# A change to a kernel

A Trainium2 kernel in raw Bass. Each change is traced through the code before it is run; then its result is given, and at the end why.

## The inputs

From the reference program:

~~~python
D_MODEL = 1024
BATCH = 1
SEQ = 1024
DEPTH = 1
DEC_BATCH = 8
DEC_SEQ = 1
PAST_LEN = 8192
PAGE_SIZE = 128
HG_DK = 64
HG_DV = 64
HG_HEADS = D_MODEL // 256
HG_KW = HG_HEADS * HG_DK
HG_WIDTH = HG_HEADS * HG_DV
HG_CHUNK = 16
MB_HEADDIM = 64
MB_HEADS = D_MODEL // 128
MB_DINNER = MB_HEADS * MB_HEADDIM
MB_GROUPS = 2
MB_DSTATE = 64
MB_CONV = 4
MB_CONV_DIM = MB_DINNER + 2 * MB_GROUPS * MB_DSTATE
MB_CHUNK = 128
RW_HEAD = 64
RW_HEADS = D_MODEL // 256
RW_WIDTH = RW_HEADS * RW_HEAD
RW_W_LORA = 32
RW_A_LORA = 32
RW_G_LORA = 64
RW_SHIFT_DIM = 3 * RW_WIDTH + RW_W_LORA + RW_A_LORA + RW_G_LORA
RW_GN_EPS = 64e-5
MIX_WIDTH = HG_WIDTH + MB_DINNER + RW_WIDTH
HG_IN = 2 * HG_KW + 2 * HG_WIDTH
MB_IN = MB_DINNER + MB_CONV_DIM + MB_HEADS
IN_DIM = HG_IN + MB_IN + RW_SHIFT_DIM
D_FF = ((8 * D_MODEL // 3 + 255) // 256) * 256
N_MOD = 6
RMS_EPS = 1e-6
kernel_name = "hymba_hgrn2_ssd_rwkv7_adaln_step"
~~~

The reference program's inputs, by name, type and shape:

~~~text
x_prompt: float32 [1, 1024, 1024]
x_sample: float32 [8, 1, 1024]
state_hgrn: float32 [1, 8, 4, 64, 64]
state_ssm: float32 [1, 8, 8, 64, 64]
state_conv: float32 [1, 8, 3, 768]
state_wkv: float32 [1, 8, 4, 64, 64]
state_shift: float32 [1, 8, 896]
c_prompt: float32 [1, 1024]
c_sample: float32 [8, 1024]
w_ada: float32 [1, 1024, 6144]
b_ada: float32 [1, 6144]
g_norm1: float32 [1, 1024]
w_in: float32 [1, 1024, 3208]
hg_lb_logits: float32 [1, 256]
hg_norm_g: float32 [1, 256]
mb_conv_w: float32 [1, 4, 768]
mb_conv_b: float32 [1, 768]
mb_dt_bias: float32 [1, 8]
mb_A_log: float32 [1, 8]
mb_D: float32 [1, 8]
mb_norm_g: float32 [1, 512]
rw_mu: float32 [1, 896]
rw_w0: float32 [1, 256]
rw_w2: float32 [1, 32, 256]
rw_a0: float32 [1, 256]
rw_a2: float32 [1, 32, 256]
rw_g2: float32 [1, 64, 256]
rw_k_k: float32 [1, 256]
rw_k_a: float32 [1, 256]
rw_r_k: float32 [1, 4, 64]
rw_ln_g: float32 [1, 256]
rw_ln_b: float32 [1, 256]
w_out: float32 [1, 1024, 1024]
g_norm2: float32 [1, 1024]
w_gate: float32 [1, 1024, 2816]
w_up: float32 [1, 1024, 2816]
w_down: float32 [1, 2816, 1024]
g_final: float32 [1024]
~~~

## The kernel

This version passes the check below. Parts that the changes do not touch are left out, as marked.

~~~python
from contextlib import ExitStack
import concourse.bass as bass
from concourse import mybir
F32 = mybir.dt.float32
F32R = mybir.dt.float32r
I32 = mybir.dt.int32
ALU = mybir.AluOpType
ACT = mybir.ActivationFunctionType
AX = mybir.AxisListType
P = 128
D = 1024
KT = D // P
SEQ = 1024
NS = 8
T = SEQ + NS
NCH = 3
CH = T // NCH
BLK = 128
NB = SEQ // BLK
# ... lines 20 to 26 left out
GROUPS = [6, 6, 5, 5]
# ... lines 28 to 51 left out
RW_DVE = ['mixed', 'squared', 'clamped', 'decays', 'operands', 'masked', 'inv0', 'inv1', 'inv2', 'inv3', 'inv4', 'inv5',
          'W1', 'U0', 'S0', 'U1', 'S1', 'o', 'centred', 'bonus', 'out']
# ... lines 54 to 64 stand in the diff
PRE_ACT = ['aexp', 'soft', 'dtexp', 'ed']
SMP_DVE = ['mixed', 'squared', 'clamped', 'vectors', 'state', 'o', 'centred', 'bonus', 'out']
# ... lines 67 to 74 left out
def step(steps, name, b=0):
    return b * len(steps) + steps.index(name) + 1
# ... lines 77 to 96 left out
def kernel_program(nc, ins, outs):
# ... lines 98 to 155 left out
    with ctx:
        def sem(name):
            return ctx.enter_context(nc.semaphore(name))
        lo = nc.sbuf_base
        hi = nc.sbuf_usable_end
        class Region:
            def __init__(self, base, limit):
                self.at, self.limit = -(-base // 64) * 64, limit
            def t(self, name, shape, dtype=F32):
                n = 4
                for s in shape[1:]:
                    n *= s
                self.at = -(-self.at // 32) * 32
                out = nc.alloc_sbuf_tensor_at(name, shape, dtype, offset=self.at)
                self.at += n
                assert self.at <= self.limit, (name, self.at, self.limit)
                return out
# ... lines 173 to 176 left out
        triu = keep.t("triu", [P, P])
# ... lines 178 to 193 left out
        h_end = hreg.at
# ... lines 195 to 197 left out
        MIX = p1.t("MIX", [P, KT, T])
        mix_end = p1.at
# ... lines 200 to 259 left out
        SWK = sreg.t("SWK", [P, 1024])
        SW1 = sreg.t("SW1", [P, 1024])
        SWV = Region(vz_at, ar_at).t("SWV", [P, 336])
        fin = Region(mx_at, vz_at)
        FST = fin.t("FST", [64, 2, P])
# ... lines 265 to 271 stand in the diff
        HF = r2.t("HF", [P, 2, BLK])
# ... lines 273 to 279 stand in the diff
        HAS = r2.t("HAS", [P, 2, 6, 2, 32])
# ... lines 281 to 283 left out
        HSH = r2.t("HSH", [P, 5, 2, 64])
# ... lines 285 to 291 stand in the diff
        CBM = r2.t("CBM", [P, 2, P])
        SEG = r2.t("SEG", [P, 8, P])
        MM = r2.t("MM", [P, 8, P])
        E2 = r2.t("E2", [P, 4, P])
        CE = r2.t("CE", [P, 4, P])
        STt = r2.t("STt", [P, 4, 64])
        YS = r2.t("YS", [P, 4, BLK])
        T4 = r2.t("T4", [P, 4, BLK])
        RM = r2.t("RM", [P, 2, BLK])
        DT = r2.t("DT", [P, 9, 8])
# ... lines 302 to 310 left out
        AEX = r2.t("AEX", [P, 8])
# ... lines 312 to 322 stand in the diff
        SO2 = r2b.t("SO2", [32, 64])
        STF = r2b.t("STF", [P, 2, P])
# ... lines 325 to 353 left out
        hgd = nc.dram_tensor("hgd", (6, P, T), F32, kind="Internal").ap()
        xbd = nc.dram_tensor("xbd", (6, P, T), F32, kind="Internal").ap()
        BK8 = [ctx.enter_context(nc.psum_tensor(f"bank{i}", [P, 512], F32)) for i in range(8)]
        def par(name, j=0, n=1):
            return PAR[:, COL[name] + j:COL[name] + j + n]
# ... lines 359 to 397 left out
        smp_dma = sem("smp_dma")
# ... lines 399 to 414 stand in the diff
        hs_dma = sem("hs_dma")
# ... lines 416 to 419 left out
        pre_dve = sem("pre_dve")
        pre_pe = sem("pre_pe")
        pre_act = sem("pre_act")
# ... lines 423 to 443 left out
        ms_dma2 = sem("ms_dma2")
# ... lines 445 to 451 stand in the diff
        pool_own = sem("pool_own")
        def linker(eng, own):
            count = [0]
            def link(ins):
                count[0] += 1
                ins.then_inc(own, 1)
                eng.wait_ge(own, count[0])
            return link
        def end_phase(eng, k, wait=True):
# ... lines 461 to 463 left out
        def smp(engine):
            counter, steps = {'dve': (smp_dve, SMP_DVE), 'pe': (smp_pe, SMP_PE), 'act': (smp_act, SMP_ACT)}[engine]
            def at(name):
# ... lines 467 to 470 left out
        def weight_view(u):
            kind, i = UNITS[u]
            if kind == 'down':
                g, d = i
                r0 = sum(GROUPS[:g]) * P
                src = w_down[0, r0:r0 + GROUPS[g] * P, d * P:(d + 1) * P]
            else:
# ... lines 478 to 480 left out
                src = w[0, :, c0 + i * P:c0 + (i + 1) * P]
# ... lines 482 to 548 left out
        PLAN1 += [('rws', s) for s in range(4)]
# ... lines 550 to 559 stand in the diff
        PLAN3 += [('mixsplit', c) for c in range(NCH)]
# ... lines 561 to 587 left out
        def _(pool):
# ... lines 589 to 662 left out
            def stage_out(q):
# ... lines 664 to 668 left out
                cols = slice(c * CH, (c + 1) * CH)
# ... lines 670 to 675 left out
            def rws(s):
                D_, T_, A_ = smp('dve'), smp('pe'), smp('act')
# ... lines 678 to 724 left out
            pool.dma_start(DTB[:, :], mb_dt_bias.broadcast_to([P, 8])).then_inc(pre_dma, 16)
# ... lines 726 to 750 stand in the diff
            g.memset(STt[:, :, :], 0.0).then_inc(pre_pool, 1)
            load_x(9, XTOK2)
            load_x(10, XTOK2)
            for what, arg in PLAN2:
# ... lines 755 to 765 stand in the diff
                        hs_dma, 16)
                    pool.wait_ge(hs_act, 3)
                    pool.dma_start(stok[:, 0:1024], STK[:, :]).then_inc(hs_dma, 16)
# ... lines 769 to 777 left out
                    pool.wait_ge(hs_dve, HS_DVE.index('state') + 1)
                    pool.dma_start(hg_s[0].rearrange("b h (r k) v -> (b h r) (k v)", r=4), SHG[:, :]).then_inc(
                        out_dma, 16)
                    pool.wait_ge(hs_dve, HS_DVE.index('osum') + 1)
# ... lines 782 to 836 left out
        def _(pe):
            mm = nc.tensor.matmul
            def turn(out, in_, n):
                return nc.tensor.transpose(out, in_, ident[0:n, 0:n])
# ... lines 841 to 855 left out
            def dense(q):
# ... lines 857 to 881 left out
                cols = slice(c * CH, (c + 1) * CH)
# ... lines 883 to 939 left out
            def rw(stage, b):
                def V(name):
                    return rw_dve, step(RW_DVE, name, b)
                def A(name):
                    return rw_act, step(RW_ACT, name, b)
# ... lines 945 to 1042 left out
            def rws(s):
                V, A = smp('dve'), smp('act')
# ... lines 1045 to 1086 left out
            H0, H1, H2, H3, M0, M1, M2, M3 = BK8
            def pre():
                pe.wait_ge(pre_dve, PRE_DVE.index('dta') + 1)
# ... lines 1090 to 1092 left out
            def hg(stage, b):
                def V(name):
# ... lines 1095 to 1102 stand in the diff
                    for j in range(2):
                        turn(H0[:, j * P:(j + 1) * P], HB[:, 4 + j, :], P)
                    for j in range(2):
                        last = turn(H0[:, (2 + j) * P:(3 + j) * P], HD[:, 5, j, :], P)
                    last.then_inc(hg_pe, 1)
# ... lines 1108 to 1116 left out
                    last.then_inc(hg_pe, 1)
                elif stage == 'state':
                    pe.wait_ge(*A('v'))
# ... lines 1120 to 1136 left out
                    last.then_inc(hg_pe, 1)
                elif stage == 'post':
                    pe.wait_ge(*V('squared'))
                    mm(H1[:, 0:2 * BLK], headsum[:, :], HT[:, :, :].rearrange("p j t -> p (j t)"), start=True,
                       stop=True).then_inc(hg_pe, 1)
                    pe.wait_ge(*V('out'))
                    turn_x(9 + b, XTOK2)
            def mb(stage, b):
                def V(name):
                    return mb_dve, step(MB_DVE, name, b)
# ... lines 1147 to 1162 stand in the diff
                    last.then_inc(mb_pe, 1)
                elif stage == 'prod':
                    pe.wait_ge(*V('m'))
                    pe.wait_ge(mb_pool, step(MB_POOL, 'ce', b))
# ... lines 1167 to 1173 left out
                    last.then_inc(mb_pe, 1)
# ... lines 1175 to 1177 left out
                    last.then_inc(mb_pe, 1)
                elif stage == 'post':
                    mb_norm_sum(A, mb_pe)
            def mb_norm_sum(A, s):
                pe.wait_ge(*A('squared'))
                for gr in range(2):
                    for t in range(2):
                        last = mm(M3[:, gr * P:(gr + 1) * P], ones[:, :], T4[:, 2 * gr + t, :], start=(t == 0),
                                  stop=(t == 1))
# ... lines 1187 to 1192 stand in the diff
                    last = turn((H2, H3)[i // 4][0:NS, (i % 4) * P:(i % 4 + 1) * P], src, P)
                last.then_inc(hs_pe, 1)
                pe.wait_ge(hs_dve, HS_DVE.index('opart') + 1)
# ... lines 1196 to 1200 left out
                pe.wait_ge(hs_dve, HS_DVE.index('squared') + 1)
# ... lines 1202 to 1211 stand in the diff
                    last = turn(M2[:, 8 * t:8 * t + 8], STOKEN[:, t * P:(t + 1) * P], NS)
# ... lines 1213 to 1219 left out
            for what, arg in PLAN2:
# ... lines 1221 to 1226 left out
                elif what == 'hgs':
                    pe.wait_ge(x_act, 9 + NB)
# ... lines 1229 to 1253 left out
        @block.scalar
# ... lines 1255 to 1260 stand in the diff
                nk = unit_k(u)
# ... lines 1262 to 1265 left out
            def bring_out(q):
# ... lines 1267 to 1271 left out
                cols = slice(c * CH, (c + 1) * CH)
# ... lines 1273 to 1286 left out
                if kind == 'ada':
                    a.activation(MOD[:, t, :], bank[:, 0:9], ACT.Identity, bias=par('b_ada', t)).then_inc(
# ... lines 1289 to 1291 left out
                elif kind in ('hgg', 'z'):
                    a.copy(MIX[:, t + (2 if kind == 'z' else 0), cols], bank[:, 0:CH]).then_inc(evac['act'], 1)
                else:
                    a.copy(STG[STAGED.index(q) % 2][:, 3:3 + CH], bank[:, 0:CH]).then_inc(evac['act'], 1)
            def x_half(i, dst):
# ... lines 1297 to 1300 left out
                a.copy(dst[:, 0:4, t0:t0 + n], BK8[b0][:, :].rearrange("p (k t) -> p k t", k=4)[:, :, 0:n]).then_inc(
# ... lines 1302 to 1307 stand in the diff
                    act.wait_ge(n_sum, n)
                a.activation((SQ, SQ2, SQ3)[n // 3][:, :, :], src[:, :, c * CH:(c + 1) * CH], ACT.Square).then_inc(
                    n_sq, 1)
            def norm_scale(n):
# ... lines 1312 to 1316 left out
                a.activation(rb[:, :], rb[:, :], ACT.Exp, scale=-0.5).then_inc(n_rs, 1)
            def norm_head(n):
# ... lines 1319 to 1324 stand in the diff
            a.copy(WDT[0][:, :, :], WDR[:, :, :]).then_inc(wdt_hi, 1)
# ... lines 1326 to 1352 left out
            def rw(stage, b):
                def V(name):
                    return rw_dve, step(RW_DVE, name, b)
# ... lines 1356 to 1365 stand in the diff
                elif stage == 'decay':
# ... lines 1367 to 1369 left out
                    a.activation(BM[:, :, :], BM[:, :, :], ACT.Exp).then_inc(rw_act, 1)
                elif stage == 'turn':
                    act.wait_ge(*T_('turned'))
# ... lines 1373 to 1385 left out
                    var_scale(BLK).then_inc(rw_act, 1)
# ... lines 1387 to 1396 stand in the diff
                    act.wait_ge(*V('vectors'))
                    a.activation(SG[:, 0:2, 0:NS], SG[:, 0:2, 0:NS], ACT.Exp).then_inc(smp_act, 1)
# ... lines 1399 to 1405 left out
            for what, arg in PLAN1:
# ... lines 1407 to 1412 left out
                elif what == 'rws':
# ... lines 1414 to 1423 stand in the diff
                link(a.activation(DTE[:, :, :], DTN[:, :, :], ACT.Exp))
                a.activation(DTE[:, :, :], DTE[:, :, :], ACT.Ln, bias=1.0).then_inc(pre_act, 1)
                act.wait_ge(pre_dve, PRE_DVE.index('dta') + 1)
                a.activation(DTE[:, :, :], DTA[:, :, :], ACT.Exp).then_inc(pre_act, 1)
                act.wait_ge(pre_dve, PRE_DVE.index('es') + 1)
                a.activation(ES[:, :, :], ES[:, :, :], ACT.Exp)
                a.activation(ED[:, :, :].rearrange("p b h -> p (b h)"), BK8[4][:, 64:128], ACT.Exp).then_inc(pre_act, 1)
            def soft(w):
                link(a.activation(HE[:, :, 0:w], HN[:, :, 0:w], ACT.Exp))
                return a.activation(HL[:, :, 0:w], HE[:, :, 0:w], ACT.Ln, bias=1.0)
# ... lines 1434 to 1437 left out
            def hg(stage, b):
                def V(name):
                    return hg_dve, step(HG_DVE, name, b)
# ... lines 1441 to 1454 stand in the diff
                    a.copy(HKT[:, :, :].rearrange("p j t -> p (j t)"), BK8[0][:, 256:512]).then_inc(hg_act, 1)
                    act.wait_ge(hg_act, step(HG_ACT, 'turned', b))
# ... lines 1457 to 1461 left out
                    last.then_inc(hg_act, 1)
                elif stage == 'post':
# ... lines 1464 to 1483 stand in the diff
                                            ACT.Exp)
                    last.then_inc(mb_act, 1)
                    act.wait_ge(*V('seg'))
                    a.activation(SEG[:, :, :], SEG[:, :, :], ACT.Exp).then_inc(mb_act, 1)
                elif stage == 'post':
                    act.wait_ge(*V('z'))
                    a.activation(T4[:, :, :], YS[:, :, :], ACT.Square).then_inc(mb_act, 1)
                    act.wait_ge(*T_('ssq'))
                    ssq_scale(BLK, BK8[7], RM, 256).then_inc(mb_act, 1)
            def hgs():
                act.wait_ge(hs_dve, HS_DVE.index('nabs') + 1)
                soft(NS).then_inc(hs_act, 1)
                act.wait_ge(hs_dve, HS_DVE.index('logf') + 1)
                a.activation(HE[:, :, 0:NS], HF[:, :, 0:NS], ACT.Exp)
                a.activation(HK[:, :, 0:NS], HK[:, :, 0:NS], ACT.Exp).then_inc(hs_act, 1)
# ... lines 1499 to 1504 left out
            def mbs():
# ... lines 1506 to 1508 left out
                act.wait_ge(ms_dve, MS_DVE.index('z') + 1)
                a.activation(T4[:, :, 0:NS], YS[:, :, 0:NS], ACT.Square).then_inc(ms_act, 1)
                act.wait_ge(ms_pe, 3)
                ssq_scale(NS, BK8[7], RM, 256).then_inc(ms_act, 1)
            for what, arg in PLAN2:
# ... lines 1514 to 1519 left out
                elif what == 'hgs':
# ... lines 1521 to 1527 stand in the diff
                u, c = QUANTA[UPS[n]]
# ... lines 1529 to 1531 left out
            for what, arg in PLAN3:
# ... lines 1533 to 1538 left out
                elif what == 'mixsplit':
                    cols = slice(arg * CH, (arg + 1) * CH)
                    a.copy(MHI[:, :, cols], MIX[:, :, cols]).then_inc(mix_hi, 1)
# ... lines 1542 to 1556 left out
        def _(dve):
# ... lines 1558 to 1634 left out
            def modulated(n, src, sh):
                c = n % 3
                cols = slice(c * CH, (c + 1) * CH)
# ... lines 1638 to 1668 left out
                v.tensor_copy(par('mb_D', 0, 4)[HP[hp]], DHEAD[HP[hp], hp:8:2])
# ... lines 1670 to 1725 left out
            def rw(stage, b):
                def V(name):
                    return rw_dve, step(RW_DVE, name, b)
                def T_(name):
                    return rw_pe, step(RW_PE, name, b)
                def A(name):
                    return rw_act, step(RW_ACT, name, b)
# ... lines 1733 to 1815 left out
            def rws(s):
                V, T_, A = smp('dve'), smp('pe'), smp('act')
# ... lines 1818 to 1829 left out
                elif s == 2:
                    dve.wait_ge(smp_dma, 7 * 16)
                    dve.wait_ge(smp_dma2, 9 * 16)
                    S = SWK[:, :].rearrange("p (v k) -> p v k", v=16)
# ... lines 1834 to 1859 left out
            for what, arg in PLAN1:
# ... lines 1861 to 1875 left out
                elif what == 'rw_final':
# ... lines 1877 to 1885 stand in the diff
                    pre_dve, 1)
                dve.wait_ge(pre_act, PRE_ACT.index('soft') + 1)
                link(v.scalar_tensor_tensor(DT[:, :, :], DTZ[:, :, :], 0.0, DTE[:, :, :], ALU.max, ALU.add))
                v.scalar_tensor_tensor(DTA[:, :, :], DT[:, :, :], -1.0, AEX[:, :].unsqueeze(1).broadcast_to([P, 9, 8]),
                                       ALU.mult, ALU.mult).then_inc(pre_dve, 1)
                dve.wait_ge(pre_pe, 1)
                link(v.tensor_copy(ACOL[:, :, :].rearrange("p b h -> p (b h)"), BK8[4][:, 0:64]))
                v.tensor_tensor(ES[:, :, :].rearrange("p b h -> p (b h)"), BK8[4][:, 64:128],
                                ACOL[:, :, :].rearrange("p b h -> p (b h)"), ALU.subtract).then_inc(pre_dve, 1)
                dve.wait_ge(pre_act, PRE_ACT.index('ed') + 1)
                for i, src in enumerate((DT, DTE)):
                    v.tensor_copy(DTW[:, i, :, :], src[:, 8, :].unsqueeze(2).broadcast_to([P, 8, 2]))
                for gr in range(2):
# ... lines 1899 to 1908 stand in the diff
            def hg_out(w, cols, s):
# ... lines 1910 to 1914 left out
            def hg(stage, b):
                def V(name):
                    return hg_dve, step(HG_DVE, name, b)
                def T_(name):
                    return hg_pe, step(HG_PE, name, b)
# ... lines 1920 to 1931 stand in the diff
                    for lv, n in enumerate(HLEV):
# ... lines 1933 to 1935 left out
                        ref = x[:, :, 0, n - 1:n].broadcast_to([P, nb, n])
                        v.tensor_tensor(d[:, :, 0, :], ref, x[:, :, 0, :], ALU.subtract)
# ... lines 1938 to 1946 stand in the diff
                        d = HD[:, lv, :, :].rearrange("p j t -> p (j t)").rearrange("p (b e r) -> p b e r", e=2, r=n)
                        for e, src in ((0, k), (1, q)):
# ... lines 1949 to 1955 stand in the diff
                    for hp, bank in ((0, H1), (1, H2)):
                        last = v.tensor_tensor(HAS[:, hp, :, :, :],
                                               bank[:, 0:384].rearrange("p (l j t) -> p l j t", l=6, j=2), mask, ALU.mult)
                    last.then_inc(hg_dve, 1)
                    dve.wait_ge(*V('masked'))
# ... lines 1961 to 1969 left out
                    last.then_inc(hg_dve, 1)
                elif stage == 'state':
# ... lines 1972 to 1980 left out
                    last.then_inc(hg_dve, 1)
                elif stage == 'post':
                    dve.wait_ge(*T_('o'))
                    v.tensor_copy(HO[:, :, :].rearrange("p j t -> p (j t)"), H3[:, 0:256]).then_inc(hg_dve, 1)
                    dve.wait_ge(*V('o'))
                    v.tensor_tensor(HT[:, :, :], HO[:, :, :], HO[:, :, :], ALU.mult).then_inc(hg_dve, 1)
                    dve.wait_ge(*A('rs'))
# ... lines 1988 to 2000 stand in the diff
                for t in range(4):
                    last = v.scalar_tensor_tensor(MIX[:, 2 + t, cols], YS[:, t, 0:w], par('mb_norm_g', t),
                                                  RM[:, t // 2, 0:w], ALU.mult, ALU.mult)
                last.then_inc(s, 1)
            def mb(stage, b):
                def V(name):
                    return mb_dve, step(MB_DVE, name, b)
                def T_(name):
                    return mb_pe, step(MB_PE, name, b)
                def A(name):
                    return mb_act, step(MB_ACT, name, b)
# ... lines 2012 to 2024 stand in the diff
                        last = v.tensor_scalar(SEG[:, h, :], (M2, M3)[h // 4][:, (h % 4) * P:(h % 4 + 1) * P],
                                               ACOL[:, b, h:h + 1], 0.0, ALU.subtract, ALU.min)
                    last.then_inc(mb_dve, 1)
                    dve.wait_ge(*A('L'))
                    for gr in range(2):
                        last = v.tensor_tensor(MM[:, 4 * gr:4 * gr + 4, :], SEG[:, 4 * gr:4 * gr + 4, :],
                                               CBM[:, gr, :].unsqueeze(1).broadcast_to([P, 4, P]), ALU.mult)
# ... lines 2032 to 2038 stand in the diff
                    v.tensor_tensor(STt[:, :, :], STt[:, :, :], M0[:, 0:256].rearrange("p (h x) -> p h x", h=4),
                                    ALU.add).then_inc(mb_dve, 1)
                    dve.wait_ge(*V('y'))
                    v.tensor_tensor(YS[:, :, :], YS[:, :, :], MIX[:, 2:6, cols], ALU.mult).then_inc(mb_dve, 1)
                elif stage == 'post':
# ... lines 2044 to 2053 stand in the diff
                W = SHT2[:, :].rearrange("p (k v) -> p k v", k=16)
                def key(i):
# ... lines 2056 to 2058 left out
                v.tensor_tensor(S, S, W, ALU.add).then_inc(hs_dve, 1)
                dve.wait_ge(hs_dve, HS_DVE.index('state') + 1)
                link(v.tensor_tensor(W, S, key(0), ALU.mult))
                v.tensor_reduce(SO[:, :], W.rearrange("p k v -> p v k"), AX.X, ALU.add).then_inc(hs_dve, 1)
                dve.wait_ge(hs_pe, 2)
                v.tensor_copy(SO2[:, :], BK8[2][0:32, 0:64]).then_inc(hs_dve, 1)
                dve.wait_ge(hs_pe, 3)
                link(v.tensor_copy(HO[:, :, 0:NS], BK8[3][:, 0:16].rearrange("p (j t) -> p j t", j=2)))
                v.tensor_tensor(HT[:, :, 0:NS], HO[:, :, 0:NS], HO[:, :, 0:NS], ALU.mult).then_inc(hs_dve, 1)
                dve.wait_ge(hs_act, HS_ACT.index('rs') + 1)
                hg_out(NS, slice(SEQ, T), hs_dve)
            def mbs():
                dve.wait_ge(ms_dma, 16 * 6)
                dve.wait_ge(ms_dma2, 11 * 16)
                S = SSM[:, :].rearrange("p (x n) -> p x n", x=32)
# ... lines 2074 to 2076 left out
                link(v.tensor_tensor(W, SV2[:, 128:160].unsqueeze(2).broadcast_to([P, 32, 64]),
                                     SV2[:, 0:64].unsqueeze(1).broadcast_to([P, 32, 64]), ALU.mult))
                link(v.tensor_tensor(S, S, W, ALU.add))
# ... lines 2080 to 2086 stand in the diff
            for what, arg in PLAN2:
                if what == 'pre':
# ... lines 2089 to 2092 left out
                    mb(what[3:], arg)
                elif what == 'hgs':
# ... lines 2095 to 2101 stand in the diff
                    v.tensor_copy(STF[:, :, :].rearrange("p a x -> p (a x)"), BK8[0][:, 0:256]).then_inc(fin_dve, 1)
            end_phase(dve, 2)
            def gu_rest(n):
                u, c = QUANTA[UPS[n]]
                f = UNITS[u][1]
                cols = slice(c * CH, (c + 1) * CH)
                t = TILE_IN_GROUP[f]
                dve.wait_ge(gu_hi, n + 1)
                v.tensor_tensor(GLO[:, t, cols], GU[n % 2][:, :], GHI[:, t, cols].bitcast(F32), ALU.subtract).then_inc(
                    gu_lo, 1)
            for what, arg in PLAN3:
# ... lines 2113 to 2118 left out
                elif what == 'mixsplit':
                    cols = slice(arg * CH, (arg + 1) * CH)
# ... lines 2121 to 2123 left out
                elif what == 'norm':
# ... lines 2125 to 2129 left out
                    else:
                        cols = slice((arg - 6) * CH, (arg - 5) * CH)
# ... lines 2132 to 2156 left out
~~~

## The check

Each version is built for the chip and then run in the instruction-level simulator with its race detector on. The run must end, and the outputs must be finite and agree with the reference within bounds. A version can fail by a data race, a semaphore race, a deadlock, NaN or inf, wrong values, a read of memory that it has not written, or a refusal by the build. The simulator fills memory that was never written with NaN and refuses most reads of bytes that still belong to an earlier tile. The race detector takes semaphore waits and drains, with what follows from them, as order. Queue order serves between TensorE's matmuls and transposes, except in the row-tile case below; on another engine it does not order a compute instruction's write after an earlier compute instruction's read, whatever the distance. It also counts as data races, when nothing orders them, two engines on one PSUM bank and 32-partition quadrant, reads included; two matmuls from different row tiles of one tiling mode into one bank and quadrant; and two Pool instructions in which different Q7 cores both read or both write the same 16 partitions, the cores being counted from each operand's start partition. A wait on an engine's compute instruction covers its earlier compute instructions. Most reads of SBUF or PSUM bytes last written under another tensor's name are refused, padding included.

## Change 1, to the kernel above

~~~diff
--- before.py
+++ after.py
@@ -54,11 +54,14 @@
 RW_PE = ['lora', 'ssq', 'turned', 'A', 'N', 'P1', 'XY1', 'P2', 'XY2', 'P3', 'XY3', 'P4', 'XY4', 'P5', 'XY5', 'T1',
          'PT', 'W1', 'U0', 'S0', 'U1', 'S1', 'mean', 'bonus', 'var']
 RW_ACT = ['lora_in', 'gates', 'rs', 'exps', 'turned', 'P1', 'P2', 'P3', 'P4', 'P5', 'T1', 'PT', 'var']
-HG_DVE = ['nabs', 'logf', 'diffs', 'factors', 'masked', 'att', 'S', 'o', 'squared', 'out']
+HGF_DVE = ['nabs', 'logf', 'diffs', 'factors']
+HGF_ACT = ['soft', 'k', 'exps']
+HG_DVE = ['masked', 'att', 'S', 'o', 'squared', 'out']
 HG_PE = ['turned', 'att', 'u', 'o', 'ssq']
-HG_ACT = ['soft', 'k', 'exps', 'turned', 'v', 'rs']
-MB_DVE = ['xdt', 'cb', 'seg', 'm', 'y', 'S', 'z', 'out']
-MB_PE = ['turned', 'acum', 'y', 'S', 'ssq']
+HG_ACT = ['turned', 'v', 'rs']
+MBF_DVE = ['xdt', 'cb']
+MB_DVE = ['seg', 'm', 'y', 'S', 'z', 'out']
+MB_PE = ['acum', 'y', 'S', 'ssq']
 MB_ACT = ['E2', 'L', 'squared', 'rs']
 MB_POOL = ['xdte', 'ce']
 PRE_DVE = ['nabs', 'dta', 'es', 'twice']
@@ -265,7 +268,7 @@
         FSH = fin.t("FSH", [9, RW_DIM])
         FCV = fin.t("FCV", [11, CONV_DIM])
         r2 = Region(h_at, h_end)
-        HB = r2.t("HB", [P, 6, BLK])
+        HB2 = [r2.t(f"HB{i}", [P, 6, BLK]) for i in range(2)]
         HN = r2.t("HN", [P, 2, BLK])
         HE = r2.t("HE", [P, 2, BLK])
         HL = r2.t("HL", [P, 2, BLK])
@@ -273,7 +276,7 @@
         HK = r2.t("HK", [P, 2, BLK])
         HBb = r2.t("HBb", [P, 2, BLK])
         HD = r2.t("HD", [P, 6, 2, BLK])
-        HX = r2.t("HX", [P, 2, BLK])
+        HX2 = [r2.t(f"HX{i}", [P, 2, BLK]) for i in range(2)]
         HQ = r2.t("HQ", [P, 2, BLK])
         HVT = r2.t("HVT", [P, 2, BLK])
         HKT = r2.t("HKT", [P, 2, BLK])
@@ -285,7 +288,6 @@
         HO = r2.t("HO", [P, 2, BLK])
         HT = r2.t("HT", [P, 2, BLK])
         HR = r2.t("HR", [P, 2, BLK])
-        XB = r2.t("XB", [P, 6, BLK])
         XD = r2.t("XD", [P, 8, 64])
         XDE = r2.t("XDE", [P, 8, 64])
         BT = r2.t("BT", [P, P])
@@ -312,11 +314,17 @@
         r2b = Region(mix_end, hi)
         XT = r2b.t("XT", [P, KT, T])
         XTOK2 = [r2b.t(f"XTOK2_{i}", [P, D]) for i in range(2)]
-        STK = r2b.t("STK", [NS, 1024])
         SHG = r2b.t("SHG", [P, 1024])
         SHT2 = r2b.t("SHT2", [P, 1024])
+        STMP = Region(r2b.at - 4 * 2048, r2b.at).t("STMP", [P, 2048])
+        SMT = r2b.t("SMT", [P, 2048])
+        xb_at = r2b.at
         SSM = r2b.t("SSM", [P, 2048])
-        SMT = r2b.t("SMT", [P, 2048])
+        STK = r2b.t("STK", [NS, 1024])
+        r2b.t("XPAD", [P, 3 * T - 3072])
+        xr1, xr2 = Region(h_end, mix_end - 4 * KT * T), Region(xb_at, r2b.at)
+        XB = [(xr1 if t < 3 else xr2).t(f"XB{t}", [P, T]) for t in range(6)]
+        XBS = r2b.t("XBS", [P, 6, NS])
         SV1 = r2b.t("SV1", [P, 128])
         SV2 = r2b.t("SV2", [P, 192])
         SO = r2b.t("SO", [P, 64])
@@ -399,16 +407,19 @@
         out_dma = sem("out_dma")
         fin_pe = sem("fin_pe")
         fin_dve = sem("fin_dve")
+        hgf_dve = sem("hgf_dve")
+        hgf_act = sem("hgf_act")
+        mbf_dve = sem("mbf_dve")
+        mbf_pe = sem("mbf_pe")
         hg_dve = sem("hg_dve")
         hg_pe = sem("hg_pe")
         hg_act = sem("hg_act")
-        hg_loaded = sem("hg_loaded")
+        hg_loaded = [sem(f"hg_loaded{i}") for i in range(2)]
         mb_dve = sem("mb_dve")
         mb_pe = sem("mb_pe")
         mb_act = sem("mb_act")
         mb_pool = sem("mb_pool")
-        mb_loaded = sem("mb_loaded")
-        mb_silu = sem("mb_silu")
+        mb_loaded = [sem(f"mb_loaded{i}") for i in range(6)]
         hs_dve = sem("hs_dve")
         hs_pe = sem("hs_pe")
         hs_act = sem("hs_act")
@@ -445,7 +456,6 @@
         ms_dma3 = sem("ms_dma3")
         silu_s = sem("silu_s")
         silu_m = sem("silu_m")
-        mb_sig = sem("mb_sig")
         pre_pool = sem("pre_pool")
         act_own = sem("act_own")
         dve_own = sem("dve_own")
@@ -550,10 +560,13 @@
         PLAN1.append(('rw_final', 0))
         HG_STAGES = ['gate', 'levels', 'att', 'state', 'post']
         MB_STAGES = ['turn', 'decay', 'prod', 'post']
-        PLAN2 = [('pre', 0)]
+        PLAN2 = [('pre', 0), ('hg_gate', 0), ('mb_turn', 0), ('hg_levels', 0)]
         for b in range(NB):
-            PLAN2 += [('hg_gate', b), ('mb_turn', b), ('hg_levels', b), ('mb_decay', b), ('hg_att', b), ('hg_state', b),
-                      ('mb_prod', b), ('hg_post', b), ('mb_post', b)]
+            PLAN2 += [('hg_att', b), ('mb_decay', b), ('hg_state', b), ('mb_prod', b)]
+            if b + 1 < NB:
+                PLAN2 += [('hg_gate', b + 1), ('mb_turn', b + 1), ('hg_post', b), ('hg_levels', b + 1), ('mb_post', b)]
+            else:
+                PLAN2 += [('hg_post', b), ('mb_post', b)]
         PLAN2 += [('hgs', 0), ('mbs', 0), ('mix_final', 0)]
         PLAN3 = [('split', i) for i, u in enumerate(SPLIT)
                  if u >= N1 and any(i in splits_at[q] for q in splits_at if q < QP1)]
@@ -726,25 +739,21 @@
             pool.dma_start(AEX[:, :], mb_A_log.broadcast_to([P, 8])).then_inc(pre_dma, 16)
             def load_hg(b):
                 w = BLK if b < NB else NS
-                if b:
-                    pool.wait_ge(hg_dve, step(HG_DVE, 'out', b - 1))
-                pool.dma_start(HB[:, :, 0:w], hgd[:, :, b * BLK:b * BLK + w].rearrange("t p c -> p t c")).then_inc(
-                    hg_loaded, 16)
-            def load_mb(b):
-                w = BLK if b < NB else NS
-                if b:
-                    pool.wait_ge(mb_dve, step(MB_DVE, 'out', b - 1))
-                pool.dma_start(XB[:, :, 0:w], xbd[:, :, b * BLK:b * BLK + w].rearrange("t p c -> p t c")).then_inc(
-                    mb_loaded, 16)
+                if b >= 2:
+                    pool.wait_ge(hg_pe, step(HG_PE, 'att', b - 2))
+                pool.dma_start(HB2[b % 2][:, :, 0:w], hgd[:, :, b * BLK:b * BLK + w].rearrange(
+                    "t p c -> p t c")).then_inc(hg_loaded[b % 2], 16)
             def mb_decay(b):
-                pool.wait_ge(mb_dve, step(MB_DVE, 'xdt', b))
+                pool.wait_ge(mbf_dve, step(MBF_DVE, 'xdt', b))
                 g.tensor_tensor(XDE[:, :, :], XD[:, :, :], ES[:, b, :].unsqueeze(2).broadcast_to([P, 8, 64]),
                                 ALU.mult).then_inc(mb_pool, 1)
                 pool.wait_ge(mb_act, step(MB_ACT, 'E2', b))
-                g.tensor_tensor(CE[:, :, :], E2[:, :, :], XB[:, 5, :].unsqueeze(1).broadcast_to([P, 4, P]),
+                g.tensor_tensor(CE[:, :, :], E2[:, :, :], XB[5][:, b * BLK:(b + 1) * BLK].unsqueeze(1).broadcast_to([P, 4, P]),
                                 ALU.mult).then_inc(mb_pool, 1)
+            for t in range(6):
+                pool.dma_start(XB[t][:, :], xbd[t]).then_inc(mb_loaded[t], 16)
             load_hg(0)
-            load_mb(0)
+            load_hg(1)
             link(g.memset(HSH[:, :, :, :], 0.0))
             link(g.memset(HAD[:, :, :], 0.0))
             link(g.memset(HVD[:, :, :, :], 0.0))
@@ -755,11 +764,10 @@
                 if what == 'mb_decay':
                     mb_decay(arg)
                 elif what == 'hg_post':
-                    load_hg(arg + 1)
                     if arg >= 2:
                         load_x(9 + arg, XTOK2)
-                elif what == 'mb_post':
-                    load_mb(arg + 1)
+                elif what == 'hg_att' and arg + 2 <= NB:
+                    load_hg(arg + 2)
                 elif what == 'hgs':
                     load_x(9 + 8, XTOK2)
                     pool.dma_start(SHG[:, :], state_hgrn[0].rearrange("b h (r k) v -> (b h r) (k v)", r=4)).then_inc(
@@ -1095,8 +1103,9 @@
                     return hg_dve, step(HG_DVE, name, b)
                 def A(name):
                     return hg_act, step(HG_ACT, name, b)
+                HB = HB2[b % 2]
                 if stage == 'att':
-                    pe.wait_ge(*V('factors'))
+                    pe.wait_ge(hgf_dve, step(HGF_DVE, 'factors', b))
                     if b:
                         pe.wait_ge(x_act, 9 + b)
                         pe.wait_ge(x_dve, 9 + b)
@@ -1147,16 +1156,22 @@
                 def A(name):
                     return mb_act, step(MB_ACT, name, b)
                 if stage == 'turn':
-                    pe.wait_ge(mb_silu, b + 1)
                     if b:
-                        pe.wait_ge(mb_dve, step(MB_DVE, 'out', b - 1))
+                        pe.wait_ge(mb_dve, step(MB_DVE, 'S', b - 1))
+                    else:
+                        pe.wait_ge(silu_m, 12)
+                        pe.wait_ge(pre_dve, PRE_DVE.index('es') + 1)
+                        pe.wait_ge(pre_act, PRE_ACT.index('ed') + 1)
+                    t_ = slice(b * BLK, (b + 1) * BLK)
                     for t in range(4):
-                        turn(M0[:, t * P:(t + 1) * P], XB[:, t, :], P)
-                    turn(M1[:, 0:P], XB[:, 4, :], P)
-                    mm(M1[:, P:2 * P], XB[0:64, 4, :], XB[0:64, 5, :], start=True, stop=True)
-                    mm(M2[:, 0:P], XB[64:P, 4, :], XB[64:P, 5, :], start=True, stop=True).then_inc(mb_pe, 1)
+                        turn(M0[:, t * P:(t + 1) * P], XB[t][:, t_], P)
+                    turn(M1[:, 0:P], XB[4][:, t_], P)
+                    mm(M1[:, P:2 * P], XB[4][0:64, t_], XB[5][0:64, t_], start=True, stop=True)
+                    mm(M2[:, 0:P], XB[4][64:P, t_], XB[5][64:P, t_], start=True, stop=True).then_inc(mbf_pe, 1)
                 elif stage == 'decay':
-                    pe.wait_ge(*V('cb'))
+                    pe.wait_ge(mbf_dve, step(MBF_DVE, 'cb', b))
+                    if b:
+                        pe.wait_ge(mb_act, step(MB_ACT, 'rs', b - 1))
                     for h in range(8):
                         last = mm((M2, M3)[h // 4][:, (h % 4) * P:(h % 4 + 1) * P],
                                   DTA[:, b, h:h + 1].broadcast_to([P, P]), triu[:, :], start=True, stop=True)
@@ -1187,6 +1202,7 @@
                 last.then_inc(s, 1)
             def hgs():
                 pe.wait_ge(hs_act, 2)
+                HB = HB2[NB % 2]
                 for i in range(8):
                     src = (HB[:, i, 0:NS] if i < 2 else HE[:, i - 2, 0:NS] if i < 4 else HK[:, i - 4, 0:NS] if i < 6
                            else HB[:, i - 2, 0:NS])
@@ -1202,10 +1218,9 @@
                 mm(H2[:, 0:2 * BLK], headsum[:, :], HT[:, :, :].rearrange("p j t -> p (j t)"), start=True,
                    stop=True).then_inc(hs_pe, 1)
             def mbs():
-                pe.wait_ge(mb_silu, NB + 1)
                 pe.wait_ge(mb_dve, step(MB_DVE, 'out', NB - 1))
                 for t in range(6):
-                    last = turn((M0, M1)[t // 4][0:NS, (t % 4) * P:(t % 4 + 1) * P], XB[:, t, 0:NS], P)
+                    last = turn((M0, M1)[t // 4][0:NS, (t % 4) * P:(t % 4 + 1) * P], XBS[:, t, :], P)
                 last.then_inc(ms_pe, 1)
                 pe.wait_ge(ms_dma3, 32)
                 for t in range(4):
@@ -1255,6 +1270,12 @@
         def _(act):
             a = nc.scalar
             link = linker(act, act_own)
+            loaded = [None]
+            def tables(name):
+                if loaded[0] != name:
+                    loaded[0] = name
+                    a.preload_act_table_set(name)
+            LN_EXP, GATES_SET, SILU_SET = 'natural_log_exp_and_others', 'sigmoid_and_others', 'silu_and_others'
             HP = [slice(0, 64), slice(64, P)]
             def split_hi(i):
                 u = SPLIT[i]
@@ -1302,6 +1323,7 @@
                     x_act, 1)
             def norm_squares(n, src, waits):
                 c = n % 3
+                tables(LN_EXP)
                 for s_, v_ in waits:
                     act.wait_ge(s_, v_)
                 if n:
@@ -1319,6 +1341,7 @@
                 act.wait_ge(n_h, n + 1)
                 c = n % 3
                 a.copy((HHI, H2I)[n // 3][:, :, c * CH:(c + 1) * CH], (H32, H322)[n // 3][:, :, :]).then_inc(n_hi, 1)
+            tables(GATES_SET)
             act.wait_ge(c_loaded, 32)
             a.activation(C9[:, 1, :], C9[:, 0, :], ACT.Sigmoid).then_inc(c_sig, 1)
             act.wait_ge(wdt_loaded, 16)
@@ -1356,10 +1379,12 @@
                 def T_(name):
                     return rw_pe, step(RW_PE, name, b)
                 if stage == 'lora':
+                    tables(GATES_SET)
                     act.wait_ge(*V('mixed'))
                     lora_in(BLK, MX, LA).then_inc(rw_act, 1)
                     act.wait_ge(*T_('lora'))
                     gates(BLK).then_inc(rw_act, 1)
+                    tables(LN_EXP)
                 elif stage == 'gate':
                     act.wait_ge(*V('clamped'))
                     kk_scale(BLK).then_inc(rw_act, 1)
@@ -1387,10 +1412,12 @@
             def rws(s):
                 V, T_ = smp('dve'), smp('pe')
                 if s == 0:
+                    tables(GATES_SET)
                     act.wait_ge(*V('mixed'))
                     lora_in(NS, MX, LA).then_inc(smp_act, 1)
                     act.wait_ge(*T_('lora'))
                     gates(NS).then_inc(smp_act, 1)
+                    tables(LN_EXP)
                     act.wait_ge(*V('clamped'))
                     kk_scale(NS).then_inc(smp_act, 1)
                 elif s == 1:
@@ -1414,10 +1441,15 @@
                     rws(arg)
             end_phase(act, 1)
             def pre():
-                for t in range(6):
+                tables(GATES_SET)
+                for t in range(12):
+                    src = MIX[:, t, :] if t < 6 else XB[t - 6][:, :]
+                    if t >= 6:
+                        act.wait_ge(mb_loaded[t - 6], 16)
                     if t >= 2:
                         act.wait_ge(silu_m, t - 1)
-                    a.activation((SMT, SSM)[t % 2][:, 0:T], MIX[:, t, :], ACT.Sigmoid).then_inc(silu_s, 1)
+                    a.activation((SMT, STMP)[t % 2][:, 0:T], src, ACT.Sigmoid).then_inc(silu_s, 1)
+                tables(LN_EXP)
                 act.wait_ge(pre_dma, 32)
                 a.activation(AEX[:, :], AEX[:, :], ACT.Exp).then_inc(pre_act, 1)
                 act.wait_ge(pre_dve, PRE_DVE.index('nabs') + 1)
@@ -1441,14 +1473,13 @@
                 def T_(name):
                     return hg_pe, step(HG_PE, name, b)
                 if stage == 'gate':
-                    act.wait_ge(*V('nabs'))
-                    soft(BLK).then_inc(hg_act, 1)
-                    act.wait_ge(*V('logf'))
-                    a.activation(HK[:, :, :], HK[:, :, :], ACT.Exp).then_inc(hg_act, 1)
-                elif stage == 'levels':
-                    act.wait_ge(*V('diffs'))
-                    a.activation(HX[:, :, :], HBb[:, :, :], ACT.Exp)
-                    a.activation(HD[:, :, :, :], HD[:, :, :, :], ACT.Exp).then_inc(hg_act, 1)
+                    act.wait_ge(hgf_dve, step(HGF_DVE, 'nabs', b))
+                    soft(BLK).then_inc(hgf_act, 1)
+                    act.wait_ge(hgf_dve, step(HGF_DVE, 'logf', b))
+                    a.activation(HK[:, :, :], HK[:, :, :], ACT.Exp).then_inc(hgf_act, 1)
+                    act.wait_ge(hgf_dve, step(HGF_DVE, 'diffs', b))
+                    a.activation(HX2[b % 2][:, :, :], HBb[:, :, :], ACT.Exp)
+                    a.activation(HD[:, :, :, :], HD[:, :, :, :], ACT.Exp).then_inc(hgf_act, 1)
                 elif stage == 'att':
                     act.wait_ge(*T_('turned'))
                     a.copy(HVT[:, :, :].rearrange("p j t -> p (j t)"), BK8[0][:, 0:256])
@@ -1464,20 +1495,12 @@
                     act.wait_ge(*T_('ssq'))
                     ssq_scale(BLK, BK8[1], HR, 64).then_inc(hg_act, 1)
                     x_half(9 + b, XT)
-            def mb_sigmoid(b):
-                w = BLK if b < NB else NS
-                act.wait_ge(mb_loaded, 16 * (b + 1))
-                if b:
-                    act.wait_ge(mb_dve, step(MB_DVE, 'out', b - 1))
-                a.activation(MM[:, 0:6, 0:w], XB[:, :, 0:w], ACT.Sigmoid).then_inc(mb_sig, 1)
             def mb(stage, b):
                 def V(name):
                     return mb_dve, step(MB_DVE, name, b)
                 def T_(name):
                     return mb_pe, step(MB_PE, name, b)
-                if stage == 'turn':
-                    mb_sigmoid(b)
-                elif stage == 'decay':
+                if stage == 'decay':
                     act.wait_ge(*T_('acum'))
                     for gr in range(2):
                         last = a.activation(E2[HP[gr], :, :].rearrange("p h t -> p (h t)"), BK8[6 + gr][HP[gr], :],
@@ -1521,7 +1544,6 @@
                     x_half(17, XT)
                     hgs()
                 elif what == 'mbs':
-                    mb_sigmoid(NB)
                     mbs()
             end_phase(act, 2)
             def gu_head(n):
@@ -1877,9 +1899,13 @@
                     rw_final()
             end_phase(dve, 1)
             def pre():
+                for t in range(12):
+                    x = MIX[:, t, :] if t < 6 else XB[t - 6][:, :]
+                    dve.wait_ge(silu_s, t + 1)
+                    v.tensor_tensor(x, x, (SMT, STMP)[t % 2][:, 0:T], ALU.mult).then_inc(silu_m, 1)
+                dve.wait_ge(silu_m, 12)
                 for t in range(6):
-                    dve.wait_ge(silu_s, t + 1)
-                    v.tensor_tensor(MIX[:, t, :], MIX[:, t, :], (SMT, SSM)[t % 2][:, 0:T], ALU.mult).then_inc(silu_m, 1)
+                    v.tensor_copy(XBS[:, t, :], XB[t][:, SEQ:T])
                 dve.wait_ge(pre_dma, 32)
                 link(v.tensor_tensor(DTZ[:, :, :], DTZ[:, :, :], DTB[:, :].unsqueeze(1).broadcast_to([P, 9, 8]), ALU.add))
                 v.scalar_tensor_tensor(DTN[:, :, :], DTZ[:, :, :], -1.0, DTZ[:, :, :], ALU.mult, ALU.min).then_inc(
@@ -1899,10 +1925,10 @@
                     last = v.tensor_copy(EDG[HP[gr], :, :], ED[HP[gr], :, 4 * gr:4 * gr + 4])
                 last.then_inc(pre_dve, 1)
                 dve.wait_ge(pre_dve, PRE_DVE.index('twice') + 1)
-            def hg_nabs(w):
+            def hg_nabs(w, HB):
                 f = HB[:, 2:4, 0:w]
                 return v.scalar_tensor_tensor(HN[:, :, 0:w], f, -1.0, f, ALU.mult, ALU.min)
-            def hg_logf(w):
+            def hg_logf(w, HB):
                 f = HB[:, 2:4, 0:w]
                 link(v.scalar_tensor_tensor(HF[:, :, 0:w], f, 0.0, HL[:, :, 0:w], ALU.min, ALU.subtract))
                 return v.tensor_tensor(HK[:, :, 0:w], HF[:, :, 0:w], f, ALU.subtract)
@@ -1920,12 +1946,15 @@
                 def A(name):
                     return hg_act, step(HG_ACT, name, b)
                 H0, H1, H2, H3 = BK8[0:4]
+                HB, HX = HB2[b % 2], HX2[b % 2]
                 if stage == 'gate':
-                    dve.wait_ge(hg_loaded, 16 * (b + 1))
-                    hg_nabs(BLK).then_inc(hg_dve, 1)
-                    dve.wait_ge(*A('soft'))
-                    hg_logf(BLK).then_inc(hg_dve, 1)
-                    dve.wait_ge(*V('logf'))
+                    dve.wait_ge(hg_loaded[b % 2], 16 * (b // 2 + 1))
+                    hg_nabs(BLK, HB).then_inc(hgf_dve, 1)
+                    dve.wait_ge(hgf_act, step(HGF_ACT, 'soft', b))
+                    if b:
+                        dve.wait_ge(hg_pe, step(HG_PE, 'att', b - 1))
+                    hg_logf(BLK, HB).then_inc(hgf_dve, 1)
+                    dve.wait_ge(hgf_dve, step(HGF_DVE, 'logf', b))
                     for j in range(2):
                         link(v.tensor_tensor_scan(HBb[:, j, :], CM32[:, :], HF[:, j, :], 0.0, ALU.mult, ALU.add))
                     cum = HBb[:, :, :].rearrange("p j t -> p (j t)")
@@ -1938,9 +1967,9 @@
                         v.tensor_tensor(d[:, :, 1, :], x[:, :, 1, :], ref, ALU.subtract)
                     x = cum.rearrange("p (b r) -> p b r", r=32)
                     v.tensor_tensor(HD[:, 5, :, :].rearrange("p j t -> p (j t)").rearrange("p (b r) -> p b r", r=32),
-                                    x[:, :, 31:32].broadcast_to([P, 8, 32]), x, ALU.subtract).then_inc(hg_dve, 1)
+                                    x[:, :, 31:32].broadcast_to([P, 8, 32]), x, ALU.subtract).then_inc(hgf_dve, 1)
                 elif stage == 'levels':
-                    dve.wait_ge(*A('exps'))
+                    dve.wait_ge(hgf_act, step(HGF_ACT, 'exps', b))
                     q = HB[:, 0:2, :].rearrange("p j t -> p (j t)")
                     k = HK[:, :, :].rearrange("p j t -> p (j t)")
                     for lv, n in enumerate(HLEV):
@@ -1949,7 +1978,9 @@
                             v.tensor_tensor(d[:, :, e, :], d[:, :, e, :],
                                             src.rearrange("p (b e r) -> p b e r", e=2, r=n)[:, :, e, :], ALU.mult)
                     v.tensor_tensor(HD[:, 5, :, :], HD[:, 5, :, :], HK[:, :, :], ALU.mult)
-                    v.tensor_tensor(HQ[:, :, :], HB[:, 0:2, :], HX[:, :, :], ALU.mult).then_inc(hg_dve, 1)
+                    if b:
+                        dve.wait_ge(hg_pe, step(HG_PE, 'o', b - 1))
+                    v.tensor_tensor(HQ[:, :, :], HB[:, 0:2, :], HX[:, :, :], ALU.mult).then_inc(hgf_dve, 1)
                 elif stage == 'att':
                     dve.wait_ge(*T_('att'))
                     mask = HMK[:, :, :].unsqueeze(2).broadcast_to([P, 6, 2, 32])
@@ -1988,13 +2019,9 @@
                     hg_out(BLK, slice(b * BLK, (b + 1) * BLK), hg_dve)
                     dve.wait_ge(*V('out'))
                     x_half(9 + b, XT)
-            def mb_silu_(b):
-                w = BLK if b < NB else NS
-                dve.wait_ge(mb_sig, b + 1)
-                v.tensor_tensor(XB[:, :, 0:w], XB[:, :, 0:w], MM[:, 0:6, 0:w], ALU.mult).then_inc(mb_silu, 1)
-            def mb_skip(w, ybank):
+            def mb_skip(w, x, ybank):
                 for t in range(4):
-                    last = v.scalar_tensor_tensor(YS[:, t, 0:w], XB[:, t, 0:w], par('mb_D', t), ybank(t), ALU.mult,
+                    last = v.scalar_tensor_tensor(YS[:, t, 0:w], x(t), par('mb_D', t), ybank(t), ALU.mult,
                                                   ALU.add)
                 return last
             def mb_out(w, cols, s):
@@ -2012,13 +2039,14 @@
                 M0, M1, M2, M3 = BK8[4:8]
                 cols = slice(b * BLK, (b + 1) * BLK)
                 if stage == 'turn':
-                    mb_silu_(b)
-                    dve.wait_ge(*T_('turned'))
+                    dve.wait_ge(mbf_pe, b + 1)
+                    if b:
+                        dve.wait_ge(mb_pool, step(MB_POOL, 'ce', b - 1))
                     v.tensor_tensor(XD[:, :, :], M0[:, :].rearrange("p (h x) -> p h x", h=8),
-                                    DT[:, b, :].unsqueeze(2).broadcast_to([P, 8, 64]), ALU.mult).then_inc(mb_dve, 1)
+                                    DT[:, b, :].unsqueeze(2).broadcast_to([P, 8, 64]), ALU.mult).then_inc(mbf_dve, 1)
                     v.tensor_copy(BT[:, :], M1[:, 0:P])
                     v.tensor_tensor(CBM[:, 0, :], M1[:, P:2 * P], triu[:, :], ALU.mult)
-                    v.tensor_tensor(CBM[:, 1, :], M2[:, 0:P], triu[:, :], ALU.mult).then_inc(mb_dve, 1)
+                    v.tensor_tensor(CBM[:, 1, :], M2[:, 0:P], triu[:, :], ALU.mult).then_inc(mbf_dve, 1)
                 elif stage == 'decay':
                     dve.wait_ge(*A('E2'))
                     for h in range(8):
@@ -2032,7 +2060,7 @@
                     last.then_inc(mb_dve, 1)
                 elif stage == 'prod':
                     dve.wait_ge(*T_('y'))
-                    mb_skip(BLK, lambda t: (M1, M2)[t // 2][:, (t % 2) * P:(t % 2 + 1) * P]).then_inc(mb_dve, 1)
+                    mb_skip(BLK, lambda t: XB[t][:, cols], lambda t: (M1, M2)[t // 2][:, (t % 2) * P:(t % 2 + 1) * P]).then_inc(mb_dve, 1)
                     dve.wait_ge(*T_('S'))
                     link(v.tensor_tensor(STt[:, :, :], STt[:, :, :], EDG[:, b, :].unsqueeze(2).broadcast_to([P, 4, 64]),
                                          ALU.mult))
@@ -2044,10 +2072,11 @@
                     dve.wait_ge(*A('rs'))
                     mb_out(BLK, cols, mb_dve)
             def hgs():
-                dve.wait_ge(hg_loaded, 16 * (NB + 1))
-                hg_nabs(NS).then_inc(hs_dve, 1)
+                HB = HB2[NB % 2]
+                dve.wait_ge(hg_loaded[NB % 2], 16 * (NB // 2 + 1))
+                hg_nabs(NS, HB).then_inc(hs_dve, 1)
                 dve.wait_ge(hs_act, HS_ACT.index('soft') + 1)
-                hg_logf(NS).then_inc(hs_dve, 1)
+                hg_logf(NS, HB).then_inc(hs_dve, 1)
                 dve.wait_ge(hs_dma, 32)
                 dve.wait_ge(hs_dma2, 11 * 16)
                 S = SHG[:, :].rearrange("p (k v) -> p k v", k=16)
@@ -2080,7 +2109,7 @@
                 link(v.tensor_tensor(W, S, SV2[:, 64:128].unsqueeze(1).broadcast_to([P, 32, 64]), ALU.mult))
                 v.tensor_reduce(SV1[:, 0:32], W, AX.X, ALU.add).then_inc(ms_dve, 1)
                 dve.wait_ge(ms_pe, 2)
-                link(mb_skip(NS, lambda t: BK8[6][:, 8 * t:8 * t + 8]))
+                link(mb_skip(NS, lambda t: XBS[:, t, :], lambda t: BK8[6][:, 8 * t:8 * t + 8]))
                 v.tensor_tensor(YS[:, :, 0:NS], YS[:, :, 0:NS], MIX[:, 2:6, SEQ:T], ALU.mult).then_inc(ms_dve, 1)
                 dve.wait_ge(ms_act, MS_ACT.index('rs') + 1)
                 mb_out(NS, slice(SEQ, T), ms_dve)
@@ -2095,7 +2124,6 @@
                     x_half(17, XT)
                     hgs()
                 elif what == 'mbs':
-                    mb_silu_(NB)
                     mbs()
                 else:
                     dve.wait_ge(fin_pe, 2)
~~~

### Trace

1. Hunks in order.
- Lists: HG_DVE, HG_ACT, MB_DVE and MB_PE split into front lists (HGF_*, MBF_DVE) and the rest.
- r2: HB and HX doubled, the block XB removed.
- r2b: STMP laid over SHG+SHT2, SMT moved, XB0-2 put between h_end and MIX, XB3-5 over SSM+STK+XPAD, XBS added.
- Semaphores: hgf_dve, hgf_act, mbf_dve, mbf_pe, arrays hg_loaded[2] and mb_loaded[6]; mb_silu and mb_sig go.
- PLAN2: gate and turn of b+1 come before the post of b.
- Pool: six whole XB loads, load_hg two ahead, CE reads XB[5].
- PE: front waits, XB slices, XBS in mbs.
- ACT: table preloads, silu over 12 tiles, exps moved into gate.
- DVE: silu over 12 tiles, XBS copies, new waits in gate, levels and turn, parameters for hg_nabs, hg_logf and mb_skip.

2. Do the counts agree? HG_DVE increments run masked, att, S, o, squared, out: six names. HG_ACT: turned, v, rs. HGF_DVE: nabs, logf, diffs, factors. HGF_ACT: soft, k, exps. MB_DVE: seg, m, y, S, z, out. MB_PE: acum, y, S, ssq. mbf_pe rises once a block and DVE waits b + 1. Every name has one increment in list order. A left-out line that still names V('xdt') would break the build; none is printed.

3. Does XB3-5 fit? SSM 8192 + STK 4096 + XPAD (3096 - 3072) * 4 = 96 gives 12384; three tiles of 4128 = 129 * 32 give 12384. The pieces before xb_at (33024, 8192, 4096, 4096, 8192) are multiples of 64, so the rounding in Region moves nothing. The fit is exact. r2 grows by 3072 + 1024 - 3072 = 1024 and r2b by 96 + 192 bytes; the totals rest on left-out lines. So does what lies between h_end and MIX.

4. Silu. ACT t writes (SMT, STMP)[t % 2] after silu_m >= t - 1, so DVE's product t - 2 has been read. t=2 waits 1, t=11 waits 10. For t >= 6 ACT waits mb_loaded[t - 6] >= 16, one full DMA each. DVE waits silu_s t + 1, then writes x in place. XBS copies follow `dve.wait_ge(silu_m, 12)`, so the same-engine read after write is ordered.

5. HB loads. Pool issues 0 and 1, then load b + 2 at hg_att b after hg_pe 'att' of b. At b=0 that is load 2 into HB2[0]: DVE's reads end with factors 0, which PE waited for; the transposes of HB[4 + j] precede 'att'. Waits are 16*(b//2+1): b=0:16, b=3:32, b=7:64. Load 8 comes at b=6; hgs waits 16*5=80 on loads 0,2,4,6,8. Can two loads on one semaphore be in flight together? Load b + 2 follows DVE's wait for load b, so no other increment can meet that wait.

6. Gate b+1 against block b. HN: DVE has waited soft b. HE and HL: ACT waited logf b, which followed soft b. HK: logf b+1 overwrites what DVE's levels b read; `dve.wait_ge(hg_pe, step(HG_PE, 'att', b - 1))` covers factors b. HD: the same wait covers PE's reads up to 'att' and the HD[5] transposes. HBb: read by DVE diffs b and ACT's HX exp; DVE waited exps b. HF: read by linked scans. HX2: ACT overwrites the slot of b-1 after diffs b+1, later on DVE than state b. HQ: closed by the wait for 'o' b-1.

7. The rest of hg. Masked b writes HAS after PE 'att' b, which waited for factors b, later than every DVE read of block b-1. HAD is written after 'o' b-1 was seen. HVT, HKT and HVD follow 'turned' b; PE order puts 'u' and 'o' of b-1 before it, and PE's state b-1 waited ACT 'v'. Bank H0 is rewritten after x_act and x_dve reach 9 + b. Which banks turn_x uses is left out; these waits stand in hg_att, where the H banks are first retaken.

8. mb turn b+1. PE waits mb_dve 'S' b: M0's reader (the STt add) and M1/M2's readers (mb_skip) are done. M3 is untouched there. mb_post b writes M3 afterwards, with readers E2 and seg covered by 'squared'. Decay b+1 overwrites M3 only after mb_act 'rs' b. For b=0, BK8[4] was read by DVE until 'es' and by ACT until 'ed'; both are waited for.

9. mb buffers. XD b+1 waits mbf_pe, which covers PE's 'y' reads, and mb_pool 'ce' b, which covers Pool's XDE read. BT and CBM: PE waited 'S' b, covering DVE's 'm'. XDE: Pool waits xdt b, after PE's turn b, after prod b-1. E2: ACT waits acum b, PE waited cb b, DVE waited ce b-1. CE: PE's 'y' b-1 lies under the same chain. YS at prod b: PE waited 'm' b, later on DVE than out b-1. T4 and RM: ACT's wait for 'z' b covers both.

10. Can the new order hang? PE: att b, decay b, state b, prod b, turn b+1, post b, mb_post b. DVE: att, decay, state, prod, gate b+1, turn b+1, post b, levels b+1, mb_post b. ACT: att, decay, gate b+1, post b, mb_post b. DVE needs ACT soft in gate and exps in levels, which ACT reaches before its post; PE's turn needs 'S' b, already passed. Pool's load_x(9 + b) needs a buffer two back. At b=0 the front stages need only pre and load 0. The last block goes to post directly. No cycle appears.

11. The riskiest alias: STK and SSM over XB3-5. ACT writes STK in hgs; its chain goes through hs_dve 'nabs' and 'logf', after DVE's y 7, and PE's prod 7 waited 'ce' 7, so Pool's XB[5] read is covered. The printed Pool lines have no SSM load before `pool.wait_ge(hs_act, 3)`; the load itself is left out, and after that wait it is ordered. mbs reads XBS, copied beforehand, so XB is not read under a new owner. SHG's load follows STMP's readers through Pool's waits on hg_pe.

12. Tables. The Trainium skill's ScalarE page on table sets says natural_log_exp_and_others has exp and ln, sigmoid_and_others sigmoid and tanh, with cheap functions everywhere; the same page says the back end puts a load before each activation that needs one. SILU_SET is not used in printed lines. Whether the preload call accepts these names is not shown. Eight more semaphores net are a small growth.

13. Weighing: no printed access is unordered, no count is off, and the exact fit closes. What is left is unseen space, the contents between h_end and MIX, and leftover names. The riskiest new access is the reuse of XB3-5's bytes by SSM and STK, closed by `pool.wait_ge(hs_act, 3)` and the hs chain. The forecast is a pass.

Verdict before the run: it passes the check (chance of passing: 77 in 100).

### Result

The version passed the check.

## Why change 1 passed

A near version failed with a data race:

~~~text
PsumBankConflict: PSUM bank conflict (core 0): DVE READ(bank4) and the earlier PE WRITE(bank4) both use PSUM bank 4, partitions 0-31, and nothing orders them: the earlier instruction is PE instruction #4191 and engine DVE is only synchronized with PE instructions through #4187.
Prior Instruction I-5838 :  PE Matmult out=[dt.float32@bank4_set+384:[[512, 128], [1, 128]]] in=[dt.float32@ident_49_set:[[128, 128], [1, 128]], dt.float32@XB3_192_set:[[1032, 128], [1, 128]]] start_tensor_calc=True stop_tensor_calc=True is_transpose=True tile_size=(128, 128) tile_position=(0, 0) 
[cut]
~~~

From that version to this one:

~~~diff
--- before.py
+++ after.py
@@ -1161,4 +1161,6 @@
                     else:
                         pe.wait_ge(silu_m, 12)
+                        pe.wait_ge(pre_dve, PRE_DVE.index('es') + 1)
+                        pe.wait_ge(pre_act, PRE_ACT.index('ed') + 1)
                     t_ = slice(b * BLK, (b + 1) * BLK)
                     for t in range(4):
~~~

The tightest place is bank 4 at the start of phase 2. In `pre`, DVE reads `BK8[4][:, 0:64]` and `BK8[4][:, 64:128]`, and ACT reads `BK8[4][:, 64:128]` for `ED`. PE then goes straight to `turn` of block 0 and transposes `XB[t]` into `M0`, which is bank 4. For b = 0, `pe.wait_ge(silu_m, 12)` does not help: DVE makes those twelve increments before it reads the bank. What holds PE back is `pe.wait_ge(pre_dve, PRE_DVE.index('es') + 1)` and `pe.wait_ge(pre_act, PRE_ACT.index('ed') + 1)`.

The near version lacks both lines. Its message names a PE transpose of `XB3` into bank 4, PE instruction #4191, against a DVE read ordered only through #4187. Four transposes stand between, one for each t. The DVE read is likely one of the two in `pre`; its line is cut. The ACT pair was not named.

In the kernel before the change, `pe.wait_ge(mb_silu, b + 1)` gave this order. DVE raised `mb_silu` after its `pre`, and needed `mb_sig`, which ACT raised after its own.

The deciding rule is the PSUM page's, and the message applies it: two engines on one bank and quadrant need an order, whatever the columns. The near version was not run on a chip.

The trace in hindsight. The forecast was right. Step 8 decided it: it names DVE's reads of `BK8[4]` until 'es' and ACT's until 'ed', and finds both waits. It does not say that `silu_m` alone would leave the bank open, which the near run shows. Recounted: 12384 bytes on both sides in step 3, 80 for the last load in step 5, eight more semaphores in step 12. Steps 3, 7, 11 and 12 leaned on left-out lines: space totals, what lies between `h_end` and `MIX`, the banks of `turn_x`, the `SSM` load and the accepted table names. The pass settles these doubts for the build and simulator, as it does step 2's doubt about leftover names.

To carry over. When a change replaces a wait with one on an earlier-raised semaphore and moves PE work forward, list every engine still reading the PSUM bank that PE writes next, and check that each reader's last read is waited for.
